# A change to a kernel

A Trainium2 kernel in raw Bass. Each change is traced through the code before it is run; then its result is given, and at the end why.

## The inputs

From the reference program:

~~~python
D_MODEL = 2048
BATCH = 1
SEQ = 256
DEPTH = 1
N_META = 16
SB_HEADS = 8
SB_HEAD_DIM = D_MODEL // 16
SB_WIDTH = SB_HEADS * SB_HEAD_DIM
POOL_WINDOWS = (2, 4, 8, 16)
POOL_GROUPS = len(POOL_WINDOWS)
POOL_WIDTH = D_MODEL // 2
POOL_GROUP_DIM = POOL_WIDTH // POOL_GROUPS
Q_BLOCK = 128
RMS_EPS = 1e-6
IN_SIZES = (SB_WIDTH, SB_WIDTH, SB_WIDTH, SB_WIDTH, POOL_WIDTH, POOL_WIDTH, D_MODEL, D_MODEL)
IN_COLS = sum(IN_SIZES)
CHUNK = 64
RET_HEADS = 8
RET_DK = D_MODEL // 16
RET_DV = D_MODEL // RET_HEADS
GDN_HEADS = 16
GDN_DK = D_MODEL // GDN_HEADS
GDN_DV = D_MODEL // GDN_HEADS
CONV_K = 4
XATTN_HEADS = 4
XATTN_DH = D_MODEL // XATTN_HEADS
MEM_TOKENS = 256
D_FF = 4 * D_MODEL
ROPE_THETA = 10000.0
NORM_EPS = 1e-6
GDN_QKV = 2 * GDN_HEADS * GDN_DK + GDN_HEADS * GDN_DV
IN_SPLITS = (RET_HEADS * RET_DK, RET_HEADS * RET_DK, RET_HEADS * RET_DV, RET_HEADS * RET_DV,
             GDN_QKV, GDN_HEADS, GDN_HEADS, GDN_HEADS * GDN_DV, D_MODEL, D_MODEL)
def setup_inputs(seed=0):
    out = dict(first_inputs(seed))
    for name, value in second_inputs(seed + 1).items():
        if name != "x":
            out[name + "_2"] = value
    return out
def setup_inputs(seed=0):
    import zlib
    import numpy as np
    out = dict(_drawn_inputs(seed))
    spreads = {}
    factors = {'norm_gain': 4.155,
     'norm_mix_g_2': 3.348,
     'ret_gn_g_2': 8.0,
     'gdn_norm_g_2': 8.0,
     'norm_x_g_2': 8.0,
     'norm_mem_g_2': 8.0,
     'norm_ffn_g_2': 13.912,
     'norm_final_g_2': 7.729}
    for name, (base, spread) in spreads.items():
        noise = np.random.default_rng([zlib.crc32(name.encode()), seed]).standard_normal(out[name].shape)
        drawn = base * np.exp(spread * noise) if base else spread * noise
        out[name] = jnp.asarray(drawn.astype(out[name].dtype))
    for name, factor in factors.items():
        out[name] = (out[name] * factor).astype(out[name].dtype)
    return out
~~~

## The kernel

This version passes the check below. Parts that the changes do not touch are left out, as marked.

~~~python
import numpy as np
import concourse.bass as bass
from concourse import mybir
ALU = mybir.AluOpType
ACT = mybir.ActivationFunctionType
F32 = mybir.dt.float32
F32R = mybir.dt.float32r
I32 = mybir.dt.int32
P = P_ = 128
D = 2048
NT = 16
T = 256
# ... lines 13 to 16 left out
def pairs():
    out = []
    def add(tag, i, src, c0, nu=2, r0=0, kt=8, nc=256):
        out.append((tag, i, src, r0, c0, nu, kt, nc))
# ... lines 21 to 44 left out
    for h in range(8):
# ... lines 46 to 48 left out
        if h % 2 == 0:
            add("gz", h // 2, "w_in_2", 12320 + 512 * (h // 2), nu=4, kt=4, nc=512)
# ... lines 51 to 86 left out
CON = {}
for _name, _n in (("ident", 128), ("ones", 128), ("nones", 128), ("ntri", 128), ("upto", 128), ("beyond", 128),
                  ("strict", 64), ("room", 128), ("eye", 64), ("below", 64), ("m2", 32), ("m4", 32), ("m8", 32),
                  ("m16", 32), ("m32", 32), ("invf", 1), ("eps6", 1), ("eps5", 1), ("eps12", 1), ("sgn", 1), ("mhalf", 4)):
    CON[_name] = (sum(n for _, n in CON.values()), _n)
NCON = sum(n for _, n in CON.values())
def constants():
# ... lines 94 to 97 left out
    tab = {
        "ident": p == f, "ones": np.ones((P, P)), "nones": -np.ones((P, P)), "ntri": -1.0 * (p >= f),
        "upto": p <= f, "beyond": p > f, "strict": g < r, "below": -1.0 * ((g == r) | ((r % 2 == 1) & (g == r - 1))),
        "eye": p % 64 == f[:, 0:64], "room": np.zeros((P, P)), "mhalf": np.full((P, 4), -0.5), "sgn": np.where(np.arange(P) < 64, -1.0, 1.0)[:, None],
# ... lines 102 to 108 left out
    for name, v in tab.items():
        o, n = CON[name]
# ... lines 111 to 137 left out
        self.steps, self.at, self.n = [], {}, {}
    def up(self, name, by=1):
        self.n[name] = self.n.get(name, 0) + by
        return self.n[name]
    def add(self, stage, key, **values):
        self.steps.append((stage, key))
        self.at[stage, key] = values
        return values
RAW, SPL = 3, 3
COLS = [(0, 256, 0), (256, 400, 112), (400, 416, 240)]
def make_plan():
    P = Plan()
    up, add, at = P.up, P.add, P.at
# ... lines 151 to 153 left out
    P.units, P.pairs = units, []
# ... lines 155 to 188 left out
        bank, freed = main.take()
# ... lines 190 to 225 left out
        full = done["unit"] + p["nu"]
# ... lines 227 to 234 left out
        full = done["unit"] + 3
# ... lines 236 to 243 left out
    def evac(stage, idx, b, full, by="ev", **more):
        s = 0 if stage in ("u", "k", "v", "gab", "res", "rv", "rg", "gta", "gz", "gtb") else up("sum")
        return add(stage, idx, b=b, full=full, sum=s, ev=up(by), **more)
# ... lines 247 to 267 left out
        t, idx, src, _, c0, nu, kt, nc = order[pi]
# ... lines 269 to 296 left out
    P.sum0 = up("nrm_vec")
# ... lines 298 to 404 left out
    P.pu_end = done["unit"]
# ... lines 406 to 429 left out
    P.layer1 = P.n["a_lo"]
# ... lines 431 to 445 left out
    P.xlast = {}
# ... lines 447 to 509 left out
        P.mixed = up("nrm_vec")
# ... lines 511 to 517 left out
        P.mix_ready = r["r"]
        yield
        finish("tok", "token")
        P.tok_ready = at["fin", "tok"]["r"]
        yield
        finish("n1")
        for _ in range(3):
# ... lines 525 to 532 left out
    P.xn = {}
# ... lines 534 to 540 left out
        for _ in range(4):
# ... lines 542 to 584 left out
    def g_ret(h):
# ... lines 586 to 595 left out
        r = add("rav", h, b=(b0, b1), bf=(f0, f1), full=up("ret_pe"), v=up("ret_vec", 8), a=up("ret_act", 2))
# ... lines 597 to 604 left out
    def g_rtr(h):
# ... lines 606 to 611 left out
        for e in range(2):
            b, bf = side.take()
            r = add("rtr", (h, e), b=b, bf=bf, full=up("ret_pe"), m=up("ret_m", 2))
            side.free(b, "ret_m", r["m"])
# ... lines 616 to 632 left out
    P.cacc, P.used = None, {}
    def ev_conv(n):
        def f(tag, h, bs, full):
            if h == 0 and n == 0:
                add("begin_gdn", 0)
            r = evac("conv", (h, n), bs, full)
            tasks.append(g_conv(n, h))
            return emptied(r)
        return f
    def g_conv(n, h):
        r = add("cv0", (h, n), v=up("cnv_vec", 4), cf=P.cacc)
        yield
        if n == 2:
            yield
        r = add("cv1", (h, n), v=up("cnv_vec", 4))
        t, tf = tmp.take()
        tmp.held.add(t)
        r = add("cvs", (h, n), t=t, tf=tf, a=up("cnv_act"))
        if n == 2:
            tasks.append(g_gdn(h))
            yield
            r = add("cvv", h, t=t, z=up("cnv_vec"))
            tmp.free(t, "cnv_vec", r["z"])
            P.cacc = ("cnv_vec", r["z"])
            P.at["got", ("v", h)] = ("cnv_vec", r["z"])
            return
# ... lines 659 to 672 stand in the diff
        P.at["got", ("qk"[n], h)] = ("cnv_vec", r["y"])
    gates, ended = set(), set()
    def gate_done(h):
        gates.add(h)
        return iter(())
    ev_gz_all, ev_gtb_all = ev_token_gate("gz", None), ev_token_gate("gtb", gate_done)
    def ev_gz(tag, h, bs, full):
        assert not h or 2 * h - 1 in ended
        return ev_gz_all(tag, h, bs, full)
    def g_gdn(h):
        b1, f1 = side.take()
        b2, f2 = side.take()
        r = add("g_dec", h, b1=b1, f1=f1, b2=b2, f2=f2, p1=up("gdn_pe"), p2=up("gdn_pe"), a1=up("gdn_vec"), a2=up("gdn_vec"),
                x=up("gdn_act"), e=up("gdn_act", 2))
        side.free(b1, "gdn_act", r["e"])
        side.held.add(b2)
        yield
        b3, f3 = side.take()
        r = add("g_mat", h, b2=b2, b3=b3, f3=f3, p3=up("gdn_pe"), o=up("gdn_vec", 4), n=up("gdn_vec", 2), m=up("gdn_vec"), w=up("gdn_vec"))
        side.free(b2, "gdn_vec", r["o"])
        side.free(b3, "gdn_vec", r["w"])
# ... lines 694 to 763 left out
    for h in range(8):
# ... lines 765 to 767 left out
        if h % 2 == 0:
            pair("N", "gz", phase3, ev_gz, half=True, ahead=h > 0, lagged=h > 0)
# ... lines 770 to 847 left out
    P.xq_end = done["unit"]
# ... lines 849 to 855 left out
    P.xo_end = done["unit"]
# ... lines 857 to 859 left out
    P.b_end = None
# ... lines 861 to 898 left out
        P.b_end = done["unit"]
    last, u = begin("N", "f2", phase_b), done["unit"]
    P.split = (u, u + 1)
# ... lines 902 to 938 left out
def program(nc, A):
    P = make_plan()
    at, units = P.at, P.units
    sems = {}
    def S(name):
        if name not in sems:
            sems[name] = nc.alloc_semaphore("s_" + name)
        return sems[name]
# ... lines 947 to 949 left out
    def place(off, shape, dt=F32, name=None):
        made[0] += 1
        return nc.alloc_sbuf_tensor_at(name or f"t{made[0]}", shape, dt, offset=off)
    class Arena:
        def __init__(self, off):
            self.off = off
        def get(self, shape, dt=F32, name=None):
# ... lines 957 to 962 left out
            return place(o, shape, dt, name)
# ... lines 964 to 975 left out
    con_off = ar.off
    con = ar.get([P_, NCON], F32, "con")
    vec = ar.get([P_, NVEC], F32, "vec")
    tmps, tmps_r = [], []
    for i in range(4):
        o = ar.off
        tmps.append(ar.get([P_, 512], F32, f"tmp{i}"))
        tmps_r.append(place(o, [P_, 512], F32R))
# ... lines 984 to 995 left out
    vst = place(Macc_end, [P_, 2 * L + 112], name="vst")
# ... lines 997 to 1035 left out
    rs1 = place(st_at, [P_, T], name="rs1_")
    acc = {"n1": place(yn_at, [P_, 512], name="nacc1_"), "n2": place(yn_at + 2048, [P_, 512], name="nacc2_")}
# ... lines 1038 to 1044 left out
    rs2_at = CON["nones"][0]
# ... lines 1046 to 1048 left out
    kpos, vpos = [], []
# ... lines 1050 to 1052 left out
    cst = block(kpos, "cst", (P_, 2, T + 3))
    cacc = block(kpos, "cacc", (P_, 2, T))
    qkv = [block(kpos, "qkv" + x) for x in "qkv"]
    dM, dE, dC = block(kpos, "dM"), block(kpos, "dE"), block(kpos, "dC")
    names = ("cross", "vb", "Mf", "qkt", "Mn", "TT")
    set0 = [block(vpos, n + "_0") for n in names]
    gz = [block(vpos, "gz_0", (P_, 512))]
    U = block(vpos, "U")
    set1_at = ar.off
    set1 = [ar.get([P_, 4, 128], name=n + "_1") for n in names]
    cross, vb, Mf, qkt, Mn, TT_ = [list(x) for x in zip(set0, set1)]
    rest_at = ar.off
    Tn = ar.get([P_, 4, 128], name="Tn")
    Cm = ar.get([P_, 2, 128], name="Cm")
    Ce = ar.get([P_, 2, 128], name="Ce")
    HALF = [slice(0, 64), slice(64, 128)]
    EARLY, LATE = HALF
    Mc = [x[:, 0:2, :].rearrange("p a (b c) -> p (a b) c", c=64) for x in Mn]
    Td = Tn[:, 0:2, :]
    T0 = Tn[:, 2:4, :].rearrange("p a (b c) -> p (a b) c", c=64)
    ob = ar.get([P_, 2, T], name="ob")
    gz.append(ar.get([P_, 512], name="gz_1"))
# ... lines 1075 to 1082 stand in the diff
    ar = Arena(rest_at)
    ar.get([P_, 1024])
    acc["n3"] = acc["n4"] = ar.get([P_, 512], name="nacc3_")
    rs = ar.get([P_, T], name="rs")
    rb = rs[:, :].unsqueeze(1).broadcast_to([P_, 2, T])
    mx = ar.get([P_, 2], name="mx")
    sm = ar.get([P_, 2], name="sm")
    ar = Arena(set1_at)
    qx = [ar.get([P_, 4, T], name=f"qx{i}") for i in range(2)]
    pxs = ar.get([P_, 2, T], name="pxs")
    pT = ar.get([P_, 2, T], name="pT")
    assert ar.off <= rest_at
    Mx = place(boff, [P_, NT, T], name="Mx")
    XT = place(kpos[0], [P_, 2, D], name="XT")
    ar = Arena(vpos[0])
    fgain = ar.get([P_, D], name="fgain")
    ss = ar.get([P_, 2, 4], name="ss")
    ssum = ar.get([P_, 2], name="ssum")
    rs5 = ar.get([P_, 2], name="rs5_")
    w5 = ar.get([P_, 2], name="w5_")
    double = [nc.alloc_psum_tensor(f"double{i}", [P_, 1024], F32) for i in range(2)]
    bank = {i: nc.alloc_psum_tensor(f"bank{i}", [P_, 512], F32) for i in range(2, 6)}
    def C(name):
        o, n = CON[name]
        return con[:, o:o + n]
# ... lines 1108 to 1128 left out
    def bc(name):
        return C(name).unsqueeze(1).broadcast_to([P_, 4, CON[name][1]])
# ... lines 1131 to 1168 left out
    RET_END = P.n["ret_m"]
    gdn_end = at["g_tr", 7]["m"]
    def tensor_program(q):
# ... lines 1172 to 1176 left out
        def ones_sum(r, src, n):
            q.matmul(bank[r["b"]][:, 0:n], C("ones"), src, start=True, stop=True, skip_group_check=True).then_inc(S("nrm_pe"), 1)
        def mm_group(out, lhsT, rhs, start=True, stop=True):
            return q.matmul(out, lhsT, rhs, start=start, stop=stop, skip_group_check=True)
        def transpose(out, in_, ident=None):
            return q.transpose(out, in_, C("ident") if ident is None else ident)
# ... lines 1183 to 1192 left out
        def mm(key):
# ... lines 1194 to 1209 left out
            for i in range(kt) if split else range(half * kt // 2, (half + 1) * kt // 2):
# ... lines 1211 to 1220 left out
                for m in (half,) if split else range(1 if kind == "G" else 2):
                    cs = slice(m * 128, (m + 1) * 128)
                    if kind == "W":
                        o, hh, hl = (leap(x, 4, 4) for x in (out[:, m * 512:m * 512 + L], both[:, 0, :], both[:, 1, :]))
                        mm_group(o, wh[:, i, cs], hh, start=first, stop=False)
                        mm_group(o, wh[:, i, cs], hl, start=False, stop=False)
                        ins = mm_group(o, wl[:, i, cs], hh, start=False, stop=last)
                    elif kind == "N":
# ... lines 1229 to 1231 left out
                        mm_group(o, hh[:, cs], h_, start=first, stop=False)
                        mm_group(o, hh[:, cs], l_, start=False, stop=False)
                        ins = mm_group(o, hl[:, cs], h_, start=False, stop=last)
                    else:
                        n, c = (nc_, slice(0, nc_)) if kind == "G" else (128, cs)
                        o, h = out[0:n, m * 512:m * 512 + 2 * T], out[0:n, m * 512:m * 512 + T]
                        if pr["tag"] in META_TAGS:
                            mm_group(o, wh[:, i, c], both, start=first, stop=False)
                            ins = mm_group(leap(h, 4, 4), wl[:, i, c], leap(hh, 4, 4), start=False, stop=last)
                        else:
                            mm_group(leap(o, 4, 8), wh[:, i, c], leap(flat(both), 4, 8), start=first, stop=False)
                            step = 8 if leads(j) else 4
                            ins = mm_group(leap(h, step, 4), wl[:, i, c], leap(hh, step, 4), start=False, stop=last)
# ... lines 1245 to 1253 left out
        def s_mix(g, r):
# ... lines 1255 to 1257 left out
            for m in range(2):
                for k in range(2):
                    ins = mm_group(bank[r["b"]][:, m * T:(m + 1) * T], poolw[:, 2 * g + k, m * 128:(m + 1) * 128],
# ... lines 1261 to 1270 left out
        def s_att_z(h, r):
# ... lines 1272 to 1274 left out
            for k, (lo, hi, c) in enumerate(COLS):
                ins = mm_group(bank[r["b"]][:, lo:hi], kT[:, h * L + k * 128:h * L + (k + 1) * 128], qT[:, h, c:T], start=k == 0, stop=k == 2)
            ins.then_inc(S("att_pe"), 1)
        def s_att_e(h, r):
            q.wait_ge(S("att_pool"), at["att_z", h]["spc"])
            sp = spb[h % 3]
            for k, (lo, hi, c) in enumerate(COLS):
                for k2 in range(k, 3):
                    lo2, hi2, c2_ = COLS[k2]
                    ins = mm_group(bank[r["b"]][:, lo + c2_ - c:hi], C("ntri") if k2 == k else C("nones"), sp[:, lo2:hi2],
                                   start=False, stop=k2 == 2)
            ins.then_inc(S("att_pe"), 1)
        def s_att_o(h, r):
# ... lines 1288 to 1290 left out
            for k, (lo, hi, c) in enumerate(COLS):
                ins = mm_group(bank[r["b"]][:, c:T], v[:, k, h * 128:(h + 1) * 128], ab[h % 2][:, lo:hi], start=k == 0, stop=k == 2)
            ins.then_inc(S("att_pe"), 1)
        def s_fin(name, r):
# ... lines 1295 to 1298 left out
            else:
                src = TOKEN[name][1]
                q.wait_ge(S("nrm_vec"), P.mixed if name == "tok" else at["fold", src]["s"])
                for k in range(2):
                    ins = mm_group(bank[r["b"]][:, k:k + 1], acc[src][:, k * 128:(k + 1) * 128], C("ones")[:, 0:1])
# ... lines 1304 to 1308 left out
        def s_gab1(_, r):
            free(r["bf"])
            q.wait_ge(S("ev"), at["gab", 0]["ev"])
            for k in range(2):
                ins = transpose(bank[r["b"]][:, 32 * k:32 * (k + 1)], tmps[r["t"]][0:32, k * 128:(k + 1) * 128], C("ident")[0:32, 0:32])
            ins.then_inc(S("gab_pe"), 1)
        def s_gab2(_, r):
            free(r["bf"])
            q.wait_ge(S("gab_vec"), at["gab1", 0]["v"])
            for k in range(2):
                mm_group(bank[r["b"]][:, k * 16:(k + 1) * 16], C("upto"), la[:, k, :])
            ins = mm_group(bank[r["b"]][:, 32:48], C("beyond"), la[:, 0, :])
            ins.then_inc(S("gab_pe"), 1)
        def s_rsc(key, r):
# ... lines 1323 to 1325 left out
            mm_group(bank[r["b"]][:, 0:256], rr[1][:, e, 0:128], rr[0][:, e, :])
            mm_group(bank[r["b"]][:, 256:384], rr[1][:, e, 128:256], rr[0][:, e, 128:256]).then_inc(S("ret_pe"), 1)
        def s_rav(h, r):
            free(r["bf"][0])
            free(r["bf"][1])
            q.wait_ge(S("ev"), at["rv", h]["ev"])
            q.wait_ge(S("ret_vec"), at["rsc", (h, 1)]["v"])
            V_ = rv[h % 2]
            for e in range(2):
                b, cs = bank[r["b"][e]], slice(e * 256, (e + 1) * 256)
                mm_group(b[:, 0:256], ST[:, e, 0:128], V_[:, 0, cs])
                mm_group(b[:, 256:512], ST[:, e, 128:256], V_[:, 0, cs], start=True, stop=False)
                ins = mm_group(b[:, 256:512], ST[:, e, 256:384], V_[:, 1, cs], start=False, stop=True)
            ins.then_inc(S("ret_pe"), 1)
        def s_rtr(key, r):
            h, e = key
            free(r["bf"])
            q.wait_ge(S("ret_vec"), at["rgt", h]["v"])
            for d in range(2):
                for n in range(2):
                    ins = transpose(bank[r["b"]][:, d * T + n * 128:d * T + (n + 1) * 128], yn[:, 2 * e + n, d * 128:(d + 1) * 128])
# ... lines 1347 to 1357 stand in the diff
        def s_g_dec(h, r):
            hd = [2 * h, 2 * h, 2 * h + 1, 2 * h + 1]
            k_ = qkv[1]
            free(r["f1"])
            q.wait_ge(S("gab_vec"), at["gab1", 0]["v"])
            for k in range(4):
                ins = mm_group(bank[r["b1"]][:, k * 128:(k + 1) * 128], la[:, k % 2, hd[k]:hd[k] + 1].broadcast_to([P_, 128]), C("upto"))
            ins.then_inc(S("gdn_pe"), 1)
            free(r["f2"])
            got("k", h)
            for k in range(4):
                ins = mm_group(bank[r["b2"]][:, k * 128:(k + 1) * 128], k_[:, k, :], k_[:, k, :])
            ins.then_inc(S("gdn_pe"), 1)
        def s_g_mat(h, r):
            free(r["f3"])
            got("q", h)
            for k in range(4):
                ins = mm_group(bank[r["b3"]][:, k * 128:(k + 1) * 128], qkv[1][:, k, :], qkv[0][:, k, :])
            ins.then_inc(S("gdn_pe"), 1)
        def s_g_x(h, r):
            free(r["bf"])
            for n, x in ((0, qkv[1]), (1, qkv[0])):
                for g in range(2):
                    ins = mm_group(bank[r["b"]][:, (2 * n + g) * 128:(2 * n + g + 1) * 128], qkv[1][:, 2 * g, :], x[:, 2 * g + 1, :])
            ins.then_inc(S("gdn_pe"), 1)
        def s_g_up(key, r):
# ... lines 1384 to 1386 left out
            for g in range(2):
                ins = mm_group(by_block(bank[r["b1"]][:, g * 128:(g + 1) * 128], d), Mc[h % 2][:, 2 * g:2 * g + 2, :],
                               odd(f2(TT_[h % 2])[:, g * 256:(g + 1) * 256], d))
            ins.then_inc(S("gdn_pe"), 1)
        def s_g_down(key, r):
# ... lines 1392 to 1395 left out
            for g in range(2):
                ins = mm_group(bank[r["b2"]][:, g * 128:(g + 1) * 128], Td[:, g, :], Cm[:, g, :])
# ... lines 1398 to 1404 left out
        def s_g_up64(h, r):
# ... lines 1406 to 1408 left out
            for g in range(2):
                two_tiles = slice(2 * g, 2 * g + 2)
                ins = mm_group(bank[r["b1"]][:, g * 128:(g + 1) * 128].rearrange("p (t c) -> p t c", t=2), f2(Mf[s])[:, g * 256:g * 256 + 128], TT_[s][:, two_tiles, LATE])
            ins.then_inc(S("gdn_pe"), 1)
        def s_g_down64(h, r):
            free(r["f2"])
            q.wait_ge(S("gdn_vec"), r["c"])
            for g in range(2):
                ins = mm_group(bank[r["b2"]][:, g * 128:(g + 1) * 128], Td[:, g, :], Ce[:, g, :])
            ins.then_inc(S("gdn_pe"), 1)
        def s_g_v(key, r):
# ... lines 1420 to 1423 left out
            for g in range(2):
                ins = mm_group(bank[r["b"]][:, g * 128:(g + 1) * 128], TT_[h % 2][:, 2 * g + t_, :], vb[h % 2][:, 2 * g + t_, :])
            ins.then_inc(S("gdn_pe"), 1)
        def s_g_o(key, r):
# ... lines 1428 to 1431 left out
            if not t_:
                for g in range(2):
                    mm_group(b[:, 256 + g * 128:256 + (g + 1) * 128], cross[s][:, g, :], U[:, g, :])
            for g in range(2):
                o = b[:, g * 128:(g + 1) * 128]
                if t_:
                    mm_group(o, cross[s][:, 2 + g, :], U[:, g, :], start=True, stop=False)
                ins = mm_group(o, qkt[s][:, 2 * g + t_, :], U[:, 2 * t_ + g, :], start=not t_, stop=True)
# ... lines 1440 to 1451 left out
        def s_x_s(h, r):
# ... lines 1453 to 1455 left out
            for n in range(2):
                for k in range(4):
                    ins = mm_group(bank[r["b"]][:, n * T:(n + 1) * T], qx[h % 2][:, k, n * 128:(n + 1) * 128],
# ... lines 1459 to 1467 left out
        def s_x_o(key, r):
# ... lines 1469 to 1472 left out
            for e in range(2):
                k = 2 * d + e
                for mt in range(2):
                    ins = mm_group(bank[r["b"]][:, e * T:(e + 1) * T], vpc[2 * h + k // 2][:, mt, (k % 2) * 128:(k % 2 + 1) * 128],
# ... lines 1477 to 1485 left out
        own = {"xt": s_xt, "r0s": s_r0s, "mix": s_mix, "vtr": s_vtr, "att_z": s_att_z, "att_e": s_att_e, "att_o": s_att_o, "fin": s_fin,
               "mixf": s_mixf, "gab1": s_gab1, "gab2": s_gab2, "rsc": s_rsc, "rav": s_rav, "rtr": s_rtr,
               "cvn": s_cvn, "g_dec": s_g_dec, "g_mat": s_g_mat, "g_up": s_g_up, "g_down": s_g_down,
# ... lines 1489 to 1491 left out
        for _ in range(6):
            mm_group(bank[2][:, 0:256], tmps[0][:, 0:128], tmps[0][:, 0:256])
        for stage, key in P.steps:
# ... lines 1495 to 1500 left out
    def scalar_program(q):
# ... lines 1502 to 1504 left out
        def s_hi(key, r):
# ... lines 1506 to 1510 left out
            q.activation(hi_of(j)[:, c], raw[j % RAW][:, c], ACT.Copy).then_inc(S("w_hi"), 1)
        def s_hi0(key, r):
# ... lines 1513 to 1515 left out
            q.activation(hi_of(j)[:, c], raw[j][:, c], ACT.Copy).then_inc(S("w_hi" if n % 2 else "first_hi"), 1)
        def s_load_vec(_, r):
            q.dma_start(vec[:, 16:NVEC], A["vec"][:, 16:NVEC]).then_inc(S("ld_vec"), 16)
        def s_ucopy(_, r):
            q.wait_ge(S("w_used"), r["full"])
            for m in range(2):
                ins = q.activation(ub[m][:, :], double[r["b"]][:, m * 512:m * 512 + L], ACT.Copy)
            ins.then_inc(S("ucopy"), 1)
        def s_a1(k, r):
# ... lines 1525 to 1530 left out
            q.activation(AL[:, k, 0, :], hs[:, k, :], ACT.Copy, scale=V("norm_gain", k)).then_inc(S("a_hi"), 1)
# ... lines 1532 to 1540 left out
        def s_r0(_, r):
            q.wait_ge(S("nrm_pe"), r["full"])
            rsqrt(r0[:, :], bank[r["b"]][:, 0:L], 1.0 / D, C("eps6"), "nrm_act", r["a"])
# ... lines 1544 to 1547 left out
        def b_hi(i, r):
            q.activation(BB[:, 2 * i:2 * i + 2, 0, :], two(tmps[r["t"]][:, :]), ACT.Copy).then_inc(S("b_hi"), 1)
# ... lines 1550 to 1581 left out
        def s_a2(k, r):
            q.wait_ge(S("w_used"), P.h_end)
            q.wait_ge(S("merged"), at["au", k]["m"])
            q.activation(A2(0, k), Macc[:, 2 * k:2 * k + 2, :], ACT.Copy).then_inc(S("a_hi"), 1)
# ... lines 1586 to 1610 left out
        def s_fin(name, r):
            q.preload_act_table_set("natural_log_exp_and_others")
            q.wait_ge(S("nrm_pe"), r["full"])
            if r["by"] == "row":
                if name == "n4":
                    q.wait_ge(S("ev"), at["xq", 7]["ev"])
                rsqrt(ROW[name][:, :], bank[r["b"]][:, 0:T], 1.0 / D, C("eps6"), "nrm_act", r["a"])
            else:
                eps = C("eps6") if name == "mem" else C("eps12")
                rsqrt(TOKEN[name][0][:, :], bank[r["b"]][:, 0:2], 1.0 / D, eps, "nrm_act", r["a"])
        def s_mixf(_, r):
            q.preload_act_table_set("natural_log_exp_and_others")
            q.wait_ge(S("nrm_pe"), r["full"])
            rsqrt(rs2, bank[r["b"]][:, 0:T], 1.0 / D, C("eps12"), "nrm_act", r["a"])
        def gained(stage, scale):
            def f(k, r):
# ... lines 1627 to 1630 left out
                q.activation(AT[:, k, 0, :], X[:, k, :], ACT.Copy, scale=scale(k)).then_inc(S("a_hi"), 1)
            return f
        def s_trig(n, r):
            if n:
                q.wait_ge(S("trig_vec"), r["v"])
                if n == 1:
                    q.activation(sinb[:, :], ang[:, :], ACT.Sin, scale=C("sgn")).then_inc(S("trig_act"), 1)
# ... lines 1638 to 1649 left out
        def s_gab2(_, r):
            q.wait_ge(S("gab_pe"), r["full"])
            b = bank[r["b"]]
            q.activation(cum[:, :, :], b[:, 0:32].rearrange("p (t c) -> p t c", t=2), ACT.Copy).then_inc(S("gab_act"), 1)
            q.activation(rest[:, :], b[:, 32:48], ACT.Copy).then_inc(S("gab_act"), 1)
        def token_sigmoid(gate):
            def f(h, r):
                for m in range(2):
                    t = tmps[r["t"][m]][:, :]
                    if gate:
                        free(r["tf"][m])
                    q.wait_ge(S("ev"), r["ev"])
                    q.activation(t, gate(h, m) if gate else t, ACT.Sigmoid).then_inc(S("sig"), 1)
            return f
        def s_rtr(key, r):
            h, e = key
            q.wait_ge(S("ret_pe"), r["full"])
            for d in range(2):
                k = 4 * h + 2 * e + d
                q.activation(Macc2[:, k, :], bank[r["b"]][:, d * T:(d + 1) * T], ACT.Copy, scale=V("ret_gn_g_2", k)).then_inc(S("ret_m"), 1)
        def s_rav(h, r):
# ... lines 1671 to 1679 stand in the diff
            q.wait_ge(S("cnv_vec"), at["cv1", key]["v"])
            q.activation(tmps[r["t"]][:, :], f2(cacc), ACT.Sigmoid).then_inc(S("cnv_act"), 1)
        def s_cvq(key, r):
# ... lines 1683 to 1690 stand in the diff
            rsqrt(tmps[r["t"]][:, :], bank[r["b"]][:, :], 1.0, C("eps6"), "cnv_act", r["a"])
        def s_g_dec(h, r):
            if not h:
                q.wait_ge(S("gab_act"), at["gab2", 0]["a"])
            q.preload_act_table_set("natural_log_exp_and_others")
            q.wait_ge(S("gdn_vec"), r["a2"])
            q.activation(f2(dE), f2(dM), ACT.Exp).then_inc(S("gdn_act"), 1)
            for g in range(2):
                row = bank[r["b1"]][:, (2 * g + 1) * 128:(2 * g + 2) * 128]
                q.activation(dC[:, g, :], row, ACT.Exp, bias=rest[:, 2 * h + g:2 * h + g + 1]).then_inc(S("gdn_act"), 1)
        def s_g_inv0(h, r):
            q.wait_ge(S("gdn_vec"), r["n"])
            for n, x in enumerate(HALF):
                for t, y in enumerate(HALF):
                    q.activation(Td[y, :, x], T0[x, t:4:2, :], ACT.Copy).then_inc(S("gdn_act"), 1)
        def s_g_down(key, r):
            h, d = key
            q.wait_ge(S("gdn_pe"), r["p2"])
            for n, x in enumerate(HALF):
                for_x = bh(r["b2"])[x, :, n * 32:(n + 1) * 32].rearrange("p k (b e) -> p k b e", e=d)
                q.activation(odds(TT_[h % 2][x, :, x], d), for_x, ACT.Copy).then_inc(S("gdn_act"), 1)
# ... lines 1712 to 1720 left out
        def s_memn(k, r):
            q.wait_ge(S(f"mb{k // 2}"), 16)
            q.wait_ge(S("w_used"), r["used"])
            q.activation(AT[:, k, 0, :], mblk[k // 2][:, k % 2 * T:(k % 2 + 1) * T], ACT.Copy,
                         scale=V("norm_mem_g_2", k)).then_inc(S("a_hi"), 1)
        def s_mv(j, r):
# ... lines 1727 to 1732 left out
            for n in range(2):
                for m in range(2):
                    o = m * 512 + n * 256
                    q.activation(vpc[2 * j + n][:, m, :], d[:, o:o + 256], ACT.Copy, scale=fmem[:, m:m + 1]).then_inc(S("eva"), 1)
        def s_a4(j, r):
            q.wait_ge(S("gdn_m"), gdn_end)
            q.wait_ge(S("w_used"), r["used"])
            q.activation(A2(0, j), Macc2[:, 2 * j:2 * j + 2, :], ACT.Copy).then_inc(S("a_hi"), 1)
# ... lines 1741 to 1747 left out
        def s_a6(j, r):
            q.wait_ge(S("w_used"), r["used"])
            q.wait_ge(S("xat_vec"), at["x_o", (j // 2, j % 2)]["o"])
            q.activation(A2(0, j), Mx[:, 2 * j:2 * j + 2, :], ACT.Copy).then_inc(S("a_hi"), 1)
# ... lines 1752 to 1761 left out
        def s_xt(key, r):
            q.wait_ge(S("xt_pe"), r["full"])
            q.activation(XT2(*key), bank[r["b"]][:, :], ACT.Copy).then_inc(S("xt"), 1)
# ... lines 1765 to 1769 left out
                q.wait_ge(S("fadd"), r["x"] - 1 + m)
                q.activation(tmps[r["t"][m]][:, :], XT2(j, m), ACT.Square, accum_out=ss[:, m, j:j + 1]).then_inc(S("fsq"), 1)
        def s_store(key, r):
            j, n, m = key
            if m and r["by"] == "act":
                q.wait_ge(S("out_act"), r["v"])
                q.dma_start(A["out"][:, m, 512 * j:512 * (j + n)], XT[:, m, 512 * j:512 * (j + n)]).then_inc(S("stored"), 16)
        def s_fsqm(m, r):
            free(r["tf"])
            q.wait_ge(S("fadd"), r["x"])
            q.activation(tmps[r["t"]][:, :], XT2(3, m), ACT.Square, accum_out=ss[:, m, 3:4]).then_inc(S("fsq"), 1)
        def s_fin5(m, r):
            q.wait_ge(S("nrm_vec"), r["s"])
            rsqrt(rs5[:, m:m + 1], ssum[:, m:m + 1], 1.0 / D, C("eps6"), "nrm_act", r["a"])
        def s_out(key, r):
            if r["by"] == "act":
                q.wait_ge(S("nrm_vec"), at["fin5", key[1]]["r"])
                q.wait_ge(S("fxg"), at["fxg", key[0]]["g"])
                q.activation(XT2(*key), XT2(*key), ACT.Copy, scale=rs5[:, key[1]:key[1] + 1]).then_inc(S("out_act"), 1)
        own = {"xt": s_xt, "tables": s_tables, "fsq": s_fsq, "fsqm": s_fsqm, "fin5": s_fin5, "out": s_out, "store": s_store, "hi": s_hi, "hi0": s_hi0, "ucopy": s_ucopy, "load_vec": s_load_vec, "a1": s_a1, "sq0": s_sq0, "r0": s_r0, "gp": s_gp, "mix": s_mix, "att_z": s_att_z, "att_e": s_att_e,
# ... lines 1790 to 1796 stand in the diff
        q.dma_start(vec[:, 0:16], A["vec"][:, 0:16]).then_inc(S("ld_gain"), 16)
        q.wait_ge(S("warm"), 1)
        q.activation(tmps[1][:, 0:1], tmps[0][:, 0:1], ACT.Copy)
        for stage, key in P.steps:
            if stage in own:
                own[stage](key, at.get((stage, key)))
    def vector_program(q):
        own_step, own_res = [0], [0]
        def tt(out, a, b, o):
            return q.tensor_tensor(out, a, b, o)
        def ts1(out, a, s, o):
            return q.tensor_scalar(out, a, s, None, o)
        def stt(out, a, s, b, o0, o1):
            return q.scalar_tensor_tensor(out=out, in0=a, scalar=s, in1=b, op0=o0, op1=o1)
        def free(f):
            if f:
                q.wait_ge(S(f[0]), f[1])
        def full(r):
            q.wait_ge(S("w_used"), r["full"])
        def parts(r):
            d = double[r["b"]][:, :].rearrange("p (m x) -> p m x", m=2)
# ... lines 1818 to 1822 left out
        def s_lo(key, r):
# ... lines 1824 to 1826 left out
            tt(lo_of(j)[:, c], raw[j % RAW][:, c], hi_of(j)[:, c].bitcast(F32), ALU.subtract).then_inc(S("w_lo"), 1)
        def s_lo0(key, r):
# ... lines 1829 to 1831 left out
            tt(lo_of(j)[:, c], raw[j][:, c], hi_of(j)[:, c].bitcast(F32), ALU.subtract).then_inc(S("w_lo" if n % 2 else "first_lo"), 1)
        def s_a1(k, r):
            q.wait_ge(S("a_hi"), r["hi"])
            stt(AL[:, k, 1, :], hs[:, k, :], V("norm_gain", k), AL[:, k, 0, :].bitcast(F32), ALU.mult, ALU.subtract).then_inc(S("a_lo"), 1)
# ... lines 1836 to 1856 left out
        def s_u(g, r):
# ... lines 1858 to 1878 left out
            for m in range(2):
                ins = stt(pooled[:, 2 * g + m, :], src[m][:, META:L], 1.0 / (2 << g), ub[m][:, META:L], ALU.mult, ALU.subtract)
# ... lines 1881 to 1888 left out
        def b_lo(i, r):
            q.wait_ge(S("b_hi"), r["hi"])
            hi = BB[:, 2 * i:2 * i + 2, 0, :].bitcast(F32)
            tt(BB[:, 2 * i:2 * i + 2, 1, :], two(tmps[r["t"]][:, :]), hi, ALU.subtract).then_inc(S("b_lo"), 1)
# ... lines 1893 to 1970 left out
        def split_low(src):
            def f(j, r):
                q.wait_ge(S("a_hi"), r["hi"])
                tt(A2(1, j), src(j), A2(0, j).bitcast(F32), ALU.subtract).then_inc(S("a_lo"), 1)
            return f
        def gained_low(gain):
            def f(k, r):
                q.wait_ge(S("a_hi"), r["hi"])
                stt(AT[:, k, 1, :], X[:, k, :], gain(k), AT[:, k, 0, :].bitcast(F32), ALU.mult, ALU.subtract).then_inc(S("a_lo"), 1)
# ... lines 1980 to 2028 left out
        def s_trig(n, r):
# ... lines 2030 to 2035 left out
            if n == 0:
# ... lines 2037 to 2039 left out
                ts1(a, a, C("invf"), ALU.mult).then_inc(S("trig_vec"), 1)
# ... lines 2041 to 2045 left out
                ts1(b, b, MAGIC, ALU.subtract).then_inc(S("trig_vec"), 1)
# ... lines 2047 to 2095 left out
        def s_rv(h, r):
            q.wait_ge(S("nrm_vec"), P.tok_ready)
            if h >= 2:
                q.wait_ge(S("ret_pe"), at["rav", h - 2]["full"])
# ... lines 2100 to 2118 left out
        def gdn_gate(h, m):
            return gz[m][:, :]
# ... lines 2121 to 2153 left out
        def s_rav(h, r):
# ... lines 2155 to 2162 left out
        def s_rn(h, r):
            if h:
                q.wait_ge(S("ret_pe"), at["rtr", (h - 1, 1)]["full"])
            else:
                q.wait_ge(S("nrm_vec"), at["fin", "n1"]["r"])
            q.wait_ge(S("ret_act"), at["rav", h]["a"])
            for k in range(4):
                q.tensor_scalar(yn[:, k, :], bank[r["b"][k // 2]][:, k % 2 * 256:(k % 2 + 1) * 256], mv[:, k, 0:1], rsd[:, k:k + 1],
                                ALU.subtract, ALU.mult).then_inc(S("ret_vec"), 1)
        def s_begin_gdn(_, r):
            q.wait_ge(S("ret_m"), RET_END)
            q.wait_ge(S("zeroed"), 5)
        last_cv = [0]
        def s_conv(key, r):
            if last_cv[0]:
                q.wait_ge(S("cnv_vec"), last_cv[0])
# ... lines 2179 to 2182 left out
        def conv_taps(key, m, value):
            h, n = key
            o = VEC["conv_w_2"][0] + (16 * n + 2 * h + m) * 4
            ts1(cacc[:, m, :], cst[:, m, 0:T], vec[:, o:o + 1], ALU.mult).then_inc(S("cnv_vec"), 1)
            for k in range(1, 4):
                q.wait_ge(S("cnv_vec"), value - 4 + k)
                stt(cacc[:, m, :], cst[:, m, k:T + k], vec[:, o + k:o + k + 1], cacc[:, m, :], ALU.mult, ALU.add).then_inc(S("cnv_vec"), 1)
        def s_cv0(key, r):
            free(r["cf"])
            q.wait_ge(S("ev"), at["conv", key]["ev"])
            conv_taps(key, 0, r["v"])
        def s_cv1(key, r):
            conv_taps(key, 1, r["v"])
            last_cv[0] = r["v"]
        def s_cvv(h, r):
            if h:
                q.wait_ge(S("gdn_pe"), at["g_vb", h - 1]["p"])
            q.wait_ge(S("cnv_act"), at["cvs", (h, 2)]["a"])
            tt(f2(qkv[2]), f2(cacc), tmps[r["t"]][:, :], ALU.mult).then_inc(S("cnv_vec"), 1)
        def s_cvq(key, r):
            h, n = key
            if h:
# ... lines 2205 to 2213 stand in the diff
            stt(x, x, float(128 ** -0.5) if key[1] == 0 else 1.0, tmps[r["t"]][:, :], ALU.mult, ALU.mult).then_inc(S("cnv_vec"), 1)
        def s_gz(h, r):
            if h:
                q.wait_ge(S("gdn_vec"), at["g_end", 2 * h - 1]["v"])
            full(r)
            by_token(lambda m: gdn_gate(h, m), r)
        def s_g_dec(h, r):
            q.wait_ge(S("gab_act"), at["gab2", 0]["a"])
            if h:
                q.wait_ge(S("gdn_act"), at["g_dec", h - 1]["x"])
            q.wait_ge(S("gdn_pe"), r["p1"])
            tt(four(dM[:, :, :]), col(cum, h), four(bk(r["b1"])), ALU.subtract).then_inc(S("gdn_vec"), 1)
            q.wait_ge(S("gdn_vec"), r["a1"])
            stt(f2(dM), f2(dM), -1.0, f2(dM), ALU.mult, ALU.min).then_inc(S("gdn_vec"), 1)
        def s_g_mat(h, r):
            s = h % 2
            if h >= 2:
                q.wait_ge(S("gdn_pe"), at["g_o", (h - 2, 1)]["p"])
            q.wait_ge(S("gdn_act"), at["g_dec", h]["x"])
            q.wait_ge(S("gdn_pe"), at["g_dec", h]["p2"])
            for k in range(4):
# ... lines 2235 to 2238 left out
            for n, x in enumerate(HALF):
                strict = C("strict")[x, :].unsqueeze(1).unsqueeze(1).broadcast_to([64, 2, 2, 64])
                tt(four(Mc[s][x, :, :]), by_half(Mf[s])[x, :, n, :, :], strict, ALU.mult).then_inc(S("gdn_vec"), 1)
            q.wait_ge(S("gdn_vec"), r["n"])
            tt(Mc[s], Mc[s], bc("eye"), ALU.subtract).then_inc(S("gdn_vec"), 1)
# ... lines 2244 to 2263 left out
        def s_g_up(key, r):
# ... lines 2265 to 2267 left out
            for t, x in enumerate(HALF):
                both = by_tile(Cm[x, :, :], t).rearrange("p g (n j) -> p g n j", n=2)
                got = by_tile(bg(r["b1"])[x, :, :], t).rearrange("p g (n j) -> p g n j", n=2)
                mask = C(f"m{d}")[x, :].unsqueeze(1).unsqueeze(1).broadcast_to([64, 2, 2, 32])
# ... lines 2272 to 2313 left out
        def s_g_end(h, r):
            q.wait_ge(S("gdn_pool"), at["g_nrm", h]["p"])
            q.wait_ge(S("gated"), at["gtb_in", h // 2]["g"])
            for k in range(4):
                o = ob[:, k // 2, k % 2 * 128:(k % 2 + 1) * 128]
                c = h % 2 * 256 + k % 2 * 128
                stt(o, o, ors[:, k:k + 1], gz[k // 2][:, c:c + 128], ALU.mult, ALU.mult).then_inc(S("gdn_vec"), 1)
# ... lines 2321 to 2324 left out
        def s_diag(_, r):
            free(r["tf"])
            q.wait_ge(S("nrm_vec"), at["fin", "mem"]["r"])
            for k in range(2):
                ts1(tmps[r["t"]][:, k * 128:(k + 1) * 128], C("ident"), fmem[:, k:k + 1], ALU.mult).then_inc(S("nrm_vec"), 1)
# ... lines 2330 to 2332 left out
        def s_memn(k, r):
            q.wait_ge(S("a_hi"), r["hi"])
            stt(AT[:, k, 1, :], mblk[k // 2][:, k % 2 * T:(k % 2 + 1) * T], V("norm_mem_g_2", k), AT[:, k, 0, :].bitcast(F32),
                ALU.mult, ALU.subtract).then_inc(S("a_lo"), 1)
# ... lines 2337 to 2413 left out
            q.wait_ge(S("nrm_act"), r["a"])
            q.wait_ge(S("nrm_vec"), r["w"])
            tt(w, w, y, ALU.mult).then_inc(S("nrm_vec"), 1)
            q.wait_ge(S("nrm_vec"), r["r"] - 2)
            stt(w, w, -0.5, y, ALU.mult, ALU.mult).then_inc(S("nrm_vec"), 1)
            q.wait_ge(S("nrm_vec"), r["r"] - 1)
            stt(y, w, 1.5, y, ALU.add, ALU.mult).then_inc(S("nrm_vec"), 1)
        def s_out(key, r):
            if r["by"] == "vec":
                j, m = key
                q.wait_ge(S("nrm_vec"), at["fin5", m]["r"])
                q.wait_ge(S("fxg"), at["fxgm", m]["g"] if j == 3 else at["fxg", j]["g"])
                src = XT2(j, m) if j < 3 else tmps[r["t"]][:, :]
                ts1(XT2(j, m), src, rs5[:, m:m + 1], ALU.mult).then_inc(S("out_vec"), 1)
        own = {"lo": s_lo, "lo0": s_lo0, "a1": s_a1, "sq0": s_sq0, "fold0": s_fold0, "r0": s_r0, "u": s_u, "gp": s_gp, "mix": s_mix, "q": s_q,
               "k": s_k, "v": s_v, "vtr": s_vtr, "att_z": s_att_z, "att_o": s_att_o, "mp": gate_in(rx), "ma": gate_in(rx), "pu": s_pu,
               "ga": s_ga, "au": s_au, "a2": split_low(lambda j: Macc[:, 2 * j:2 * j + 2, :]),
               "a3": gained_low(lambda k: g12[:, k:k + 1]), "a5": gained_low(lambda k: V("norm_x_g_2", k)),
               "a7": gained_low(lambda k: V("norm_ffn_g_2", k)), "a4": split_low(lambda j: Macc2[:, 2 * j:2 * j + 2, :]),
               "a6": split_low(lambda j: Mx[:, 2 * j:2 * j + 2, :]), "begin2": s_begin2, "res": s_res, "nrm": s_nrm,
               "fold": s_fold, "fin": s_fin, "mixs": s_mixs, "mixf": s_mixf, "xn": s_xn, "trig": s_trig, "gab": s_gab, "gab1": s_gab1,
# ... lines 2435 to 2441 stand in the diff
               "x_t": s_x_t, "x_o": s_x_o, "f1": s_f1, "f2": s_f2, "fxg": s_fxg, "f2m": s_f2m, "fxgm": s_fxgm, "fin5": s_fin5, "out": s_out}
        for stage, key in P.steps:
            if stage in own:
                own[stage](key, at.get((stage, key)))
    def gpsimd_program(q):
        def causal(buf):
            for lo, n, b0 in ((0, 128, META), (256, 128, 0), (400, 16, 0)):
                q.affine_select(out=buf[:, lo:lo + n], in_=buf[:, lo:lo + n], compare_op=ALU.is_gt, fill=0.0, base=b0,
                                pattern=[[1, n]], channel_multiplier=-1).then_inc(S("att_pool"), 1)
        def free(f):
            if f:
                q.wait_ge(S(f[0]), f[1])
        q.memset(tmps[0][:, 0:256], 0.0).then_inc(S("warm"), 1)
        for stage, key in P.steps:
            r = at.get((stage, key))
            if stage == "pad_k":
                q.wait_ge(S("a_lo"), NT)
                q.wait_ge(S("nrm_vec"), at["r0", 0]["r"])
                q.memset(kT[:, 8 * L:8 * L + 112], 0.0).then_inc(S("pad"), 1)
            elif stage == "pad_v":
                q.wait_ge(S("b_lo"), at["mix", 3]["lo"])
# ... lines 2463 to 2483 left out
            elif stage == "g_nrm":
# ... lines 2485 to 2489 left out
                q.tensor_tensor(ors[:, :], ors[:, :], C("mhalf"), ALU.pow).then_inc(S("gdn_pool"), 1)
# ... lines 2491 to 2493 left out
            elif stage == "begin_gdn":
                q.wait_ge(S("ret_m"), RET_END)
# ... lines 2496 to 2498 left out
    def sync_program(q):
# ... lines 2500 to 2516 left out
        def s_load_mb(n, r):
            name, value = (("cnv_vec", at["cv1", (7, 2)]["v"]), ("cnv_vec", at["cvv", 7]["z"]), ("gdn_act", at["g_dec", 7]["x"]),
# ... lines 2519 to 2533 left out
        for stage, key in P.steps:
# ... lines 2535 to 2595 left out
~~~

## The check

Each version is built for the chip and then run in the instruction-level simulator with its race detector on. The run must end, and the outputs must be finite and agree with the reference within bounds. A version can fail by a data race, a semaphore race, a deadlock, NaN or inf, wrong values, a read of memory that it has not written, or a refusal by the build. The simulator fills memory that was never written with NaN and refuses most reads of bytes that still belong to an earlier tile. The race detector takes semaphore waits and drains, with what follows from them, as order. Queue order serves between TensorE's matmuls and transposes, except in the row-tile case below; on another engine it does not order a compute instruction's write after an earlier compute instruction's read, whatever the distance. It also counts as data races, when nothing orders them, two engines on one PSUM bank and 32-partition quadrant, reads included; two matmuls from different row tiles of one tiling mode into one bank and quadrant; and two Pool instructions in which different Q7 cores both read or both write the same 16 partitions, the cores being counted from each operand's start partition. A wait on an engine's compute instruction covers its earlier compute instructions. Most reads of SBUF or PSUM bytes last written under another tensor's name are refused, padding included.

## Change 1, to the kernel above

~~~diff
--- before.py
+++ after.py
@@ -659,14 +659,12 @@
         yield
         if h:
             lo_to(done["lo"] + 1)
-        r = add("cvq", (h, n), t=t, z=up("cnv_vec"), a=up("cnv_act", 2))
-        yield
-        r = add("cvl", (h, n), t=t, lo=up("cnv_vec"))
+        r = add("cvq", (h, n), t=t, z=up("cnv_vec"), a=up("cnv_act"))
+        P.cacc = ("cnv_vec", r["z"])
         yield
         b, bf = side.take()
         r = add("cvn", (h, n), t=t, b=b, bf=bf, full=up("cnv_pe"), a=up("cnv_act", 2))
         side.free(b, "cnv_act", r["a"] - 1)
-        P.cacc = ("cnv_pe", r["full"])
         yield
         r = add("cvy", (h, n), t=t, y=up("cnv_vec"))
         tmp.free(t, "cnv_vec", r["y"])
@@ -1075,8 +1073,6 @@
     osum = ar.get([P_, 4], name="osum")
     ors = ar.get([P_, 4], name="ors")
     mrow = ar.get([P_, T], name="mrow")
-    cacc_r = place(kpos[1], [P_, 512], F32R, name="cacc_r")
-    ones_r = place(con_off + 4 * CON["room"][0], [P_, P_], F32R, name="ones_r")
     mblk = [place(kpos[n], [P_, 512], name=f"mblk{n}") for n in (0, 1, 5, 6, 3, 4, 2, 7)]
     kpc = mblk
     vpc = [place(o, [P_, 2, 256], name=f"vpc{n}") for n, o in enumerate(vpos)]
@@ -1347,11 +1343,8 @@
             ins.then_inc(S("ret_pe"), 1)
         def s_cvn(key, r):
             free(r["bf"])
-            q.wait_ge(S("ones_r"), 1)
             q.wait_ge(S("cnv_act"), at["cvq", key]["a"])
-            mm_group(bank[r["b"]][:, :], ones_r[:, :], cacc_r[:, :], start=True, stop=False)
-            q.wait_ge(S("cnv_vec"), at["cvl", key]["lo"])
-            mm_group(bank[r["b"]][:, :], ones_r[:, :], tmps_r[r["t"]][:, :], start=False, stop=True).then_inc(S("cnv_pe"), 1)
+            mm_group(bank[r["b"]][:, :], C("ones"), tmps[r["t"]][:, :]).then_inc(S("cnv_pe"), 1)
         def got(what, h):
             name, value = at["got", (what, h)]
             q.wait_ge(S(name), value)
@@ -1671,9 +1664,6 @@
             q.preload_act_table_set("natural_log_exp_and_others")
             q.wait_ge(S("ret_vec"), r["v"])
             rsqrt(rsd[:, :], mv[:, :, 1], 1.0, C("eps5"), "ret_act", r["a"])
-        def s_begin_gdn(_, r):
-            q.wait_ge(S("ret_m"), RET_END)
-            q.activation(ones_r[:, :], C("ones"), ACT.Copy).then_inc(S("ones_r"), 1)
         def s_cvs(key, r):
             q.preload_act_table_set("sigmoid_and_others")
             free(r["tf"])
@@ -1683,8 +1673,6 @@
             q.wait_ge(S("cnv_vec"), r["z"])
             s = tmps[r["t"]][:, :]
             q.activation(s, f2(qkv[key[1]]), ACT.Square).then_inc(S("cnv_act"), 1)
-            q.wait_ge(S("cnv_act"), r["a"] - 1)
-            q.activation(cacc_r[:, :], s, ACT.Copy).then_inc(S("cnv_act"), 1)
         def s_cvn(key, r):
             q.preload_act_table_set("natural_log_exp_and_others")
             q.wait_ge(S("cnv_pe"), r["full"])
@@ -1790,7 +1778,7 @@
                "mp": sigmoid_in_place, "ma": sigmoid_in_place, "ga": s_ga, "a2": s_a2, "nrm": s_nrm, "fin": s_fin, "mixf": s_mixf,
                "a3": gained("a3", lambda k: g12[:, k:k + 1]), "a5": gained("a5", lambda k: V("norm_x_g_2", k)),
                "a7": gained("a7", lambda k: V("norm_ffn_g_2", k)), "trig": s_trig, "gab1": s_gab1, "gab2": s_gab2, "rg_sig": token_sigmoid(lambda h, m: Gt[h % 2][:, m, :]),
-               "gta_sig": token_sigmoid(None), "rtr": s_rtr, "rav": s_rav, "begin_gdn": s_begin_gdn, "cvs": s_cvs, "cvq": s_cvq, "cvn": s_cvn,
+               "gta_sig": token_sigmoid(None), "rtr": s_rtr, "rav": s_rav, "cvs": s_cvs, "cvq": s_cvq, "cvn": s_cvn,
                "gz_sig": token_sigmoid(lambda h, m: gz[m][:, :]), "gtb_sig": token_sigmoid(None), "g_dec": s_g_dec, "g_inv0": s_g_inv0, "g_down": s_g_down,
                "g_nrm": s_g_nrm, "memn": s_memn, "mv": s_mv, "a4": s_a4, "x_s": s_x_s,
                "a6": s_a6, "f1": s_f1}
@@ -2205,9 +2193,6 @@
                 q.wait_ge(S("gdn_pe"), at["g_x", h - 1]["p"])
             q.wait_ge(S("cnv_act"), at["cvs", key]["a"])
             tt(f2(qkv[n]), f2(cacc), tmps[r["t"]][:, :], ALU.mult).then_inc(S("cnv_vec"), 1)
-        def s_cvl(key, r):
-            q.wait_ge(S("cnv_act"), at["cvq", key]["a"])
-            tt(tmps_r[r["t"]][:, :], tmps[r["t"]][:, :], cacc_r[:, :].bitcast(F32), ALU.subtract).then_inc(S("cnv_vec"), 1)
         def s_cvy(key, r):
             q.wait_ge(S("cnv_act"), at["cvn", key]["a"])
             x = f2(qkv[key[1]])
@@ -2435,7 +2420,7 @@
                "gab2": s_gab2, "rq": ev_rqk(0), "rk": ev_rqk(1), "rv": s_rv, "rg": s_rg, "rg_in": gate_on(ret_gate, None, "rg"), "gta": s_token_gate, "gta_in": gate_on(ret_gate, "rg_in", "gta"),
                "rgt": s_rgt, "rope": s_rope,
                "rsc": s_rsc, "rav": s_rav, "rn": s_rn, "begin_gdn": s_begin_gdn, "conv": s_conv, "cv0": s_cv0,
-               "cv1": s_cv1, "cvv": s_cvv, "cvq": s_cvq, "cvl": s_cvl, "cvy": s_cvy, "gz": s_gz,
+               "cv1": s_cv1, "cvv": s_cvv, "cvq": s_cvq, "cvy": s_cvy, "gz": s_gz,
                "gz_in": gate_on(gdn_gate, None, "gz"), "gtb": s_token_gate, "gtb_in": gate_on(gdn_gate, "gz_in", "gtb"), "g_dec": s_g_dec,
                "g_mat": s_g_mat, "g_inv0": s_g_inv0, "g_up": s_g_up, "g_down": s_g_down, "g_x": s_g_x, "g_up64": s_g_up64, "g_down64": s_g_down64, "g_vb": s_g_vb, "g_v": s_g_v,
                "g_o": s_g_o, "g_end": s_g_end, "g_tr": s_g_tr, "diag": s_diag, "rmem": s_rmem, "memn": s_memn, "mk": s_mk, "xq": s_xq, "x_s": s_x_s,
~~~

### Trace

1. The diff, hunk by hunk.
- Plan, `g_conv`: `cvq` counts one `cnv_act` instead of two; the `cvl` step, its `cnv_vec` count and one `yield` go; `P.cacc` becomes `("cnv_vec", r["z"])`, set at `cvq` instead of at `cvn`.
- Buffers: `cacc_r` (bytes of `kpos[1]`) and `ones_r` (bytes of constant `room`) go.
- Tensor `s_cvn`: the `ones_r` and `cvl` waits go; two F32R matmuls become one F32 matmul, `C("ones")` by `tmps[r["t"]]`, into the same bank.
- Scalar: `s_begin_gdn` goes with its `ret_m` wait; `s_cvq` loses the own-engine wait and the Copy into `cacc_r`; the table loses `begin_gdn`.
- Vector: `s_cvl` and its table entry go.

2. Do the semaphore counts still match? Per q or k conv, `cnv_vec` gets 4 (`cv0`), 4 (`cv1`), 1 (`cvq`), 1 (`cvy`), or 10. The issuing code gives 4 taps, 4 taps, one `tt`, one `stt`: 10. For v it is 4, 4, 1.
`cnv_act` gets 1 (`cvs`), 1 (`cvq`), 2 (`cvn`) for q or k, and 1 for v.
Taking the first conv to run without another between, `cvs` is 1, `cvq` has a=2 from the single Square, `cvn` has a=4 from `rsqrt`, whose call is unchanged and was already counted 2. For h=0, q, then k, then v, the total is 4, 8, 9; a whole head adds 9, so eight heads end at 72.
If steps interleave, plan and engines still go through the same `P.steps`, so the values follow that order. `cnv_pe` stays one per q or k, and the single matmul carries the one increment.

3. Is `tmps[t]` safe through its uses? Sigmoid writes all 512 columns in `cvs`. Vector's `cvq` product reads them and raises `z`. Scalar does `q.wait_ge(S("cnv_vec"), r["z"])` and only then writes the Square over them, which closes that write after read.
The matmul waits `at["cvq", key]["a"]`, now exactly the Square's own increment, so it cannot pass on the Sigmoid alone. `rsqrt` writes the tile after `q.wait_ge(S("cnv_pe"), r["full"])`, so the PE has finished reading. `cvy` waits for `cvn`'s last count, and the tile is freed at `y`. Each handover is a completion wait.
The bytes are read under `tmps`, the name under which Sigmoid and Square write all of them. The `tmps_r` write that used to stand between is gone.

4. Can `cacc` be overwritten too early, now that its freeing moves from the matmul to `z`? `block` calls give `cst` `kpos[0]` and `cacc` `kpos[1]`; the old later release existed because `cacc_r` lay there. With it gone, `cacc` is read by the taps, by `s_cvs` on Scalar and by `s_cvq` or `s_cvv` on Vector.
`s_cvq` waits for `cvs`'s `cnv_act` before its product, so `z` implies that the Scalar read is over too. The Square reads `f2(qkv[key[1]])`, not `cacc`. The next `cv0` does `free(r["cf"])` before `ts1(cacc...)`. With the first conv's numbers, `cv1` has v=8 and z=9: the next `cv0` waits for 9.
For v, `cvv` sets `P.cacc` itself. The first conv has `P.cacc = None`, and nothing has used the buffer for a conv yet.
Finally `s_load_mb` for block 1 waits `at["cvv", 7]["z"]`; `cvq` of (7,1) precedes it on Vector, and no PE read of `kpos[1]` is left to cover.

5. Does the missing `yield` change plan order harmfully? The runner of `tasks` is left out. What is printed: all yields before `cvq` are unchanged, and `P.cacc` is set at an earlier point than before, so a later `cv0` is less likely to take a stale value. `cvn` and `cvy` come sooner, so `got` for q and k is registered sooner and the tile and bank are given back sooner. `lo_to` still runs once per q or k conv. No wait turns towards a later step: `cvn` waits for `cvq`, and `cvy` for `cvn`. The exact shift of bank takes cannot be written out.

6. What else rested on the removed waits? The PE's `ones_r` wait also implied `ret_m` at `RET_END`. The new chain is: PE waits on Scalar's Square, which waits on Vector's `z`, and Vector passed `s_begin_gdn`, which still does `q.wait_ge(S("ret_m"), RET_END)`. The order therefore survives by transitivity.
Scalar's removed `ret_m` wait was on its own `s_rtr` increments. `s_cvs` waits for `cv1`, behind the same Vector wait, so the later Scalar writes into the reused blocks stay ordered. Vector's and Pool's `begin_gdn` branches stay, as does the plan step that feeds them.
The remaining question is `qkv`: the Square reads it, `cvy` overwrites it in place after `cvn`'s count, and that count comes behind the Square on Scalar. Ordered.

7. Is the new matmul legal, and are its operands written? Both operands are F32 in SBUF, 128 partitions; weights are 128 columns, moving 512. The Trainium skill's TensorE page gives a moving maximum of 128×512 for all dtypes. The output is 512 fp32, 2 KiB, one bank, matching the PSUM page's limit. `mm_group` defaults to start and stop both true, so the single matmul opens its own group in the bank obtained through `free(r["bf"])`.
`C("ones")` is `con[:, 128:256]`, and the PE already multiplies by it in `ones_sum` and `s_fin`, with the `tok` sum planned before this phase. Could a reuse of constants have overwritten it? `rs2_at = CON["nones"][0]` is column 256, just past `ones`; 256 columns from there cover `nones` and `ntri`. Lines 1046 to 1048 are left out, but the start lies beyond `ones`. The old Scalar Copy also read these same columns at this phase.

8. Are the values the same? Before, the square was split into a rounded high part and the remainder, and both were summed against ones. Now the fp32 square is summed directly in fp32, with the same column sums of 128 partitions broadcast to all partitions. `rsqrt` keeps scale 1.0 and `eps6`, and `cvy` its factor. At worst, the rounding of the sum differs.

9. Are any names left dangling? In the printed lines no use of `cvl`, `cacc_r`, `ones_r` or `s_begin_gdn` on Scalar remains. The `room` constant stays loaded and merely goes unused here. SBUF use does not grow, since both removed tensors were aliases.

10. Weighing. No fault was found. The riskiest new access is the next conv's write of `cacc` released at `z`; it is closed by `tt(f2(qkv[n]), f2(cacc), ...)` carrying `z` behind the `cvs` wait, with `free(r["cf"])` before the taps. Next is the PE read of `tmps[t]`, closed by the `cvq` count. What remains uncertain is the unseen task runner after one `yield` fewer. The forecast is a pass.

Verdict before the run: it passes the check (chance of passing: 90 in 100).

### Result

The version passed the check.

## Why change 1 passed

A near version failed with a data race:

~~~text
RaceCondition: Single-core race (core 0)
WRITE(cacc_132) without proper synchronization with prior op READ(cacc_r_161) which is PE instruction #6035, but this WRITE is only synchronized with PE instructions through #6018.
Prior Instruction I-6885 :  PE Matmult wait:S[s_cnv_act]>=3 out=[dt.float32@bank2_set:[[512, 128], [1, 512]]] in=[dt.float32r@cacc_r_161_set:[[512, 128], [1, 512]], dt.float32r@ones_r_162_set:[[128, 128], [1, 128]]] start_tensor_calc=True stop_tensor_calc=False tile_size=(128, 128) tile_position=(0, 0) 
[cut]
~~~

From that version to this one (the hunks that bear on the fault; 5 others are left out):

~~~diff
--- before.py
+++ after.py
@@ -660,13 +660,10 @@
         if h:
             lo_to(done["lo"] + 1)
-        r = add("cvq", (h, n), t=t, z=up("cnv_vec"), a=up("cnv_act", 2))
-        yield
-        r = add("cvl", (h, n), t=t, lo=up("cnv_vec"))
-        yield
+        r = add("cvq", (h, n), t=t, z=up("cnv_vec"), a=up("cnv_act"))
+        P.cacc = ("cnv_vec", r["z"])
         yield
         b, bf = side.take()
         r = add("cvn", (h, n), t=t, b=b, bf=bf, full=up("cnv_pe"), a=up("cnv_act", 2))
         side.free(b, "cnv_act", r["a"] - 1)
-        P.cacc = ("cnv_pe", r["full"])
         yield
         r = add("cvy", (h, n), t=t, y=up("cnv_vec"))
@@ -1077,6 +1074,4 @@
     ors = ar.get([P_, 4], name="ors")
     mrow = ar.get([P_, T], name="mrow")
-    cacc_r = place(kpos[1], [P_, 512], F32R, name="cacc_r")
-    ones_r = place(con_off + 4 * CON["room"][0], [P_, P_], F32R, name="ones_r")
     mblk = [place(kpos[n], [P_, 512], name=f"mblk{n}") for n in (0, 1, 5, 6, 3, 4, 2, 7)]
     kpc = mblk
@@ -1349,9 +1344,6 @@
         def s_cvn(key, r):
             free(r["bf"])
-            q.wait_ge(S("ones_r"), 1)
             q.wait_ge(S("cnv_act"), at["cvq", key]["a"])
-            mm_group(bank[r["b"]][:, :], ones_r[:, :], cacc_r[:, :], start=True, stop=False)
-            q.wait_ge(S("cnv_vec"), at["cvl", key]["lo"])
-            mm_group(bank[r["b"]][:, :], ones_r[:, :], tmps_r[r["t"]][:, :], start=False, stop=True).then_inc(S("cnv_pe"), 1)
+            mm_group(bank[r["b"]][:, :], C("ones"), tmps[r["t"]][:, :]).then_inc(S("cnv_pe"), 1)
         def got(what, h):
             name, value = at["got", (what, h)]
~~~

The weak spot is reuse of `cacc`. `g_conv` stores the release of `cacc` in `P.cacc` when the plan is made, and the next `cv0` copies it as `cf=P.cacc`. A `cv0` planned before that assignment takes a stale release.

In the near version the PE read `cacc_r`, placed at `kpos[1]`, the bytes of `cacc`. It set `P.cacc = ("cnv_pe", r["full"])` only at `cvn`, after three yields following `cvq`. The message shows the cost: the PE read of `cacc_r_161`, #6035, is unordered with a write of `cacc_132` synchronised only through PE #6018. Its wait, `s_cnv_act>=3`, fits the first conv (one for `cvs`, two for `cvq`). The writer is cut off; it is likely a tap of the next conv. The kernel before the change had the same late release with one yield fewer, and passed.

Here the PE reads `tmps[r["t"]]`, so the last reader of `cacc` is the `cvq` product on Vector. `P.cacc = ("cnv_vec", r["z"])` is set right there. That product first waits for the `cvs` read on Scalar, so `free(r["cf"])` in `s_cv0` covers both. The yields before `cvq` are unchanged, so the release is stored earlier than in the passing kernel.

The rule, from the check's statement, is that only waits and drains, with what follows from them, order a write after another engine's read.

On a chip. No chip run of this version is shown, and a pass in the simulator leaves that open.

The trace in hindsight. The forecast was right. Step 4 decided it: no PE read of `kpos[1]` is left for the release of `cacc` to cover, and `z` stands behind the `cvs` wait. Step 5 gave the other half, that `P.cacc` is set earlier, "so a later `cv0` is less likely to take a stale value".

Step 5 has one false phrase: "`lo_to` still runs once per q or k conv". The code says `if h:`, so it does not run for h=0; it runs once only for h from 1 to 7.

Step 5 rested on the left-out task runner. Step 4's placing of `cacc` at `kpos[1]` rested on the left-out `block`, though the removed `cacc_r` line supports it. Step 7 leaned on left-out lines after `rs2_at`. The pass settles these doubts for the check.

To carry over. When a buffer's release is recorded by a plan generator and copied by a later stage, check that it names the last reader, aliases included, and is stored before the next writer's step is planned. Added yields can make the copied release stale.
